# A change to a kernel

A Trainium2 kernel in raw Bass. Each change is traced through the code before it is run; then its result is given, and at the end why.

## The inputs

From the reference program:

~~~python
D_MODEL = 1024
BATCH = 1
SEQ = 512
DEPTH = 2
N_A_LAYERS = DEPTH // 2
N_B_LAYERS = DEPTH - N_A_LAYERS
SSM_EXPAND = 2
D_INNER = SSM_EXPAND * D_MODEL
SSM_HEAD_DIM = 64
SSM_HEADS = D_INNER // SSM_HEAD_DIM
SSM_GROUPS = 4
SSM_STATE = 128
CONV_WIDTH = 4
CHUNK = 256
CONV_DIM = D_INNER + 2 * SSM_GROUPS * SSM_STATE
SSM_IN_DIM = D_INNER + CONV_DIM + SSM_HEADS
MLA_HEADS = 16
QK_NOPE = 64
QK_ROPE = 32
V_HEAD = 64
Q_LORA = 384
KV_LORA = 256
ROPE_BASE = 10000.0
Q_BLOCK = 128
MLA_IN_DIM = Q_LORA + MLA_HEADS * V_HEAD
EPS = 1e-6
DEPTH_2 = 1
CHUNK_2 = 128
A_WIDTH = D_MODEL
A_HEADS = 8
A_HEAD_DIM = A_WIDTH // A_HEADS
B_WIDTH = D_MODEL
B_GROUPS = 16
B_GROUP_DIM = B_WIDTH // B_GROUPS
CONV_WIDTH_2 = 3
D_FF = ((8 * D_MODEL // 3 + 127) // 128) * 128
N_IN = 2 * A_WIDTH + 3 * B_WIDTH + 2 * D_MODEL
_drawn_inputs = setup_inputs
def setup_inputs(seed=0):
    out = dict(first_inputs(seed))
    for name, value in second_inputs(seed + 1).items():
        if name != "x":
            out[name + "_2"] = value
    return out
def setup_inputs(seed=0):
    import zlib
    import numpy as np
    out = dict(_drawn_inputs(seed))
    spreads = {}
    factors = {'g_pre': 3.906,
     'ssm_conv_b': 4.161,
     'ssm_g_out': 6.064,
     'kv_g_in': 8.0,
     'kv_g_latent': 8.0,
     'mla_g_q': 8.0,
     'g_final': 82.313,
     'sgu_norm_2': 100.375,
     'sgu_b_2': 92.041,
     'ffn2_norm_2': 20.116,
     'ssm_D': 2.926,
     'ffn1_norm_2': 8.0,
     'mix_norm_2': 3.879,
     'conv_w_2': 3.138,
     'w_proj_b_2': 3.172}
    for name, (base, spread) in spreads.items():
        noise = np.random.default_rng([zlib.crc32(name.encode()), seed]).standard_normal(out[name].shape)
        drawn = base * np.exp(spread * noise) if base else spread * noise
        out[name] = __import__('jax').numpy.asarray(drawn.astype(out[name].dtype))
    for name, factor in factors.items():
        out[name] = (out[name] * factor).astype(out[name].dtype)
    return out
~~~

## The kernel

This version passes the check below. Parts that the changes do not touch are left out, as marked.

~~~python
from contextlib import ExitStack
import numpy as np
import concourse.bass as bass
from concourse import mybir
F32 = mybir.dt.float32
F32R = mybir.dt.float32r
BF16 = mybir.dt.bfloat16
I32 = mybir.dt.int32
ACT = mybir.ActivationFunctionType
ALU = mybir.AluOpType
AX = mybir.AxisListType
D = 1024
S = 512
KT = D // 128
EPS = 1e-6
FT = 22
NR = 4
NS = 3
AHEAD = NS - 1
BIG = -3.0e38
SCALE = 96 ** -0.5
OFF = [0, 512, 896, 1152]
POFF = [0, 128, 384, 768]
TOFF = [0, 512, 1024, 896]
MLA_ORDER = [3, 4, 5, 6, 0, 1, 2, 7, 8, 9, 10]
VECS = [("g_pre0", 8), ("g_pre1", 8), ("conv_w", 96), ("conv_b", 24), ("ssm_D", 16), ("g_out", 16),
# ... lines 27 to 29 left out
def vec_columns():
    at, out = 0, {}
    for name, n in VECS:
        out[name] = (at, n)
        at += n
    return out, at
def conv_units(g):
    return [32 + g, 36 + g] + [16 + 4 * g + j for j in range(4)]
def pair_units():
    z, out = 0, []
    for g in range(4):
        rest = conv_units(g + 1) if g < 3 else []
        for j in range(4):
            mine = []
            for i in range(2):
                if rest and not (i == 1 and j % 2 == 1):
                    mine.append(rest.pop(0))
                else:
                    mine.append(z)
                    z += 1
            out.append(mine)
    return out
def unit_order():
    seq = [("ssm_in", 40)]
    seq += [("ssm_in", n) for n in conv_units(0)]
    for units in pair_units():
        seq += [("ssm_in", n) for n in units]
    seq += [("ssm_in", 14), ("ssm_in", 15)]
    seq += [("ssm_out_a", k) for k in range(8)]
    seq += [("ssm_out_b", n) for n in range(8)]
    seq += [("kv_down", k) for k in range(4)]
    seq += [("mla_in", n) for n in MLA_ORDER]
    seq += [("ukv_v", n) for n in range(2)]
    seq += [("qk", n) for n in range(8)]
    seq += [("mla_out", n) for n in range(8)]
    for f in ("ffn1", "ffn2"):
        for j in range(FT):
            seq += [(f + "_in", j), (f + "_in", FT + j)]
        seq += [(f + "_out", 3 * c + n) for c in range(8) for n in range(3)]
        if f == "ffn1":
            seq += [("mix_v", n) for n in range(8)]
            seq += [("mix_in", n) for n in range(8)]
            for j in range(8):
                seq += [("mix_in", 16 + j), ("mix_in", 24 + j), ("mix_in", 8 + j)]
            for j in range(8):
                seq += [("mix_in", 32 + j), ("proj_a", j), ("mix_in", 40 + j), ("proj_b", j)]
            seq += [("mix_out", n) for n in range(8)]
    return seq
def turn_pieces():
    rest, out = 2 * np.pi, []
    for _ in range(4):
        e = np.floor(np.log2(rest))
        c = np.floor(rest / 2.0 ** (e - 7)) * 2.0 ** (e - 7)
        out.append(float(c))
        rest -= c
    return out + [float(np.float32(rest))]
class Sem:
    def __init__(self, handle):
        self.handle = handle
        self.count = 0
class Queue:
    def __init__(self, sem):
        self.sem = sem
        self.steps = []
        self.met = {}
    def wait(self, *marks):
        for m in marks:
            if m is None:
                continue
            if isinstance(m, list):
                self.wait(*m)
                continue
            sem, value = m
            if self.met.get(sem, 0) < value:
                self.met[sem] = value
                self.steps.append(lambda e, s=sem.handle, v=value: e.wait_ge(s, v))
    def run(self, make, *marks, mark=True):
        self.wait(*marks)
        if not mark:
            self.steps.append(make)
            return None
        self.sem.count += 1
        self.steps.append(lambda e, s=self.sem.handle: make(e).then_inc(s, 1))
        return (self.sem, self.sem.count)
    def load(self, out, in_, sem, *marks):
        self.wait(*marks)
        sem.count += 16
        self.steps.append(lambda e: e.dma_start(out, in_).then_inc(sem.handle, 16))
        return (sem, sem.count)
    def now(self):
        return (self.sem, self.sem.count)
def build(nc, dr, out):
    top = ExitStack()
    with top:
        def sem(name):
            return Sem(top.enter_context(nc.semaphore(name)))
        def sb(name, shape, dt=F32, stack=top):
            return stack.enter_context(nc.sbuf_tensor(name, shape, dt))
        P = Queue(sem("s_pe"))
        A = Queue(sem("s_act"))
        V = Queue(sem("s_dve"))
        G = Queue(sem("s_pool"))
        L = Queue(sem("s_sp"))
        def mm(o, l, r, start, stop, *after, mark=False):
            return P.run(lambda e: e.matmul(o, l, r, start=start, stop=stop), *after, mark=mark)
        def flip(o, i, ident, *after, mark=False):
            return P.run(lambda e: e.transpose(o, i, ident), *after, mark=mark)
        def act(o, i, f, *after, **kw):
            return A.run(lambda e: e.activation(o, i, f, **kw), *after)
        def tt(o, a, b, op, *after):
            return V.run(lambda e: e.tensor_tensor(o, a, b, op), *after)
        def ts(o, a, s1, s2, op0, op1, *after):
            if s2 is None:
                return V.run(lambda e: e.tensor_scalar(o, a, s1, None, op0), *after)
            return V.run(lambda e: e.tensor_scalar(o, a, s1, s2, op0, op1), *after)
        def stt(o, a, s, b, op0, op1, *after):
            return V.run(lambda e: e.scalar_tensor_tensor(out=o, in0=a, scalar=s, in1=b, op0=op0, op1=op1), *after)
        def recip(o, a, *after):
            return V.run(lambda e: e.reciprocal(o, a), *after)
        def vcopy(o, a, *after):
            return V.run(lambda e: e.tensor_copy(o, a), *after)
# ... lines 151 to 153 left out
        XR = sb("XR", [128, KT, S], F32R)
        XL = sb("XL", [128, KT, S], F32R)
        H = sb("H", [128, KT, S])
        SQ = [sb(f"SQ{i}", [128, S]) for i in range(2)]
        DG = sb("DG", [128, 4, 128])
        ACC = sb("ACC", [128, S])
        TB = sb("TB", [128, S])
        RS = sb("RS", [128, S])
        cols, nv = vec_columns()
        vec = sb("vec", [128, nv])
        ident = sb("ident", [128, 128])
        ones = sb("ones", [128, 128])
        identb = sb("identb", [128, 128], BF16)
        mneg = sb("mneg", [128, 128], BF16)
        SV, SS, RN, RQ, RT, RP = [sb(n, [128, 4]) for n in ("SV", "SS", "RN", "RQ", "RT", "RP")]
        gain2 = sb("gain2", [128, KT])
        PB = [top.enter_context(nc.psum_tensor(f"pb{i}", [128, S], F32)) for i in range(8)]
        s_raw = [sem(f"s_raw{i}") for i in range(NR)]
        s_x = [sem(f"s_x{i}") for i in range(KT)]
        s_vec = sem("s_vec")
        s_misc = [sem(f"s_misc{i}") for i in range(4)]
        s_out = sem("s_out")
        def col(name, i=0):
            at = cols[name][0] + i
            return vec[:, at:at + 1]
        seq = unit_order()
        hi, lo, used = [], [], []
        asked = [0]
        def stream(i):
            for j in range(len(hi), min(i + AHEAD + 1, len(seq))):
                while asked[0] <= j:
                    fetch(asked[0])
                src = raw[j % NR][:, 0:width(j)]
                r, l = wr[j % NS][:, 0:width(j)], wl[j % NS][:, 0:width(j)]
                free = used[j - NS] if j >= NS else None
                hi.append(act(r, src, ACT.Copy, (s_raw[j % NR], 16 * (j // NR + 1)), free))
                lo.append(tt(l, src, r.bitcast(F32), ALU.subtract, hi[j]))
            while asked[0] < min(i + AHEAD + 1 + NR, len(seq)):
                fetch(asked[0])
        def width(j):
            return dr[seq[j][0]][seq[j][1]].shape[1]
        def fetch(j):
            name, n = seq[j]
            free = [hi[j - NR], lo[j - NR]] if j >= NR else None
            L.load(raw[j % NR][:, 0:width(j)], dr[name][n], s_raw[j % NR], free)
            asked[0] += 1
        def take(name, n):
            i = len(used)
            assert seq[i] == (name, n), (seq[i], name, n)
            stream(i)
            P.wait(lo[i])
            return wr[i % NS], wl[i % NS]
        def done(mark):
            used.append(mark)
        bank_free = [None] * 8
        class Ring:
            def __init__(self, ids):
                self.ids, self.at = ids, 0
            def next(self):
                b = self.ids[self.at % len(self.ids)]
                self.at += 1
                return b
        def open_bank(b):
            P.wait(bank_free[b])
            return PB[b]
        def three(o, wr_, wl_, xr, xl, first, last, mark=False):
            mm(o, wr_, xr, first, False)
            mm(o, wr_, xl, False, False)
            return mm(o, wl_, xr, False, last, mark=mark)
        later = []
        tile_no = [0]
        def defer(task, tiles=1):
            later.append((tile_no[0] + tiles, task))
        def catch_up(due=None):
            for entry in [t for t in later if due is None or t[0] <= due]:
                if entry in later:
                    later.remove(entry)
                    entry[1]()
        def tile_of(ring, name, n, xr, xl, k=KT, ready=None):
            tile_no[0] += 1
            b = ring.next()
            o = open_bank(b)
            r, l = take(name, n)
            for t in range(k):
                if t == k - 1:
                    catch_up(tile_no[0])
                if ready:
                    P.wait(ready[t])
                c = slice(128 * t, 128 * t + 128)
                m = three(o[:, :], r[:, c], l[:, c], xr[:, t, :], xl[:, t, :], t == 0, t == k - 1, mark=t == k - 1)
            done(m)
            return b, o, m
        def split(r, l, src, gain, *after):
            if gain is None:
                a = act(r, src, ACT.Copy, *after)
                return tt(l, src, r.bitcast(F32), ALU.subtract, a, *after)
            a = act(r, src, ACT.Copy, *after, scale=gain)
            return stt(l, src, gain, r.bitcast(F32), ALU.mult, ALU.subtract, a, *after)
        sq_free = [None, None]
        sq_due = [False, False]
        sq_at = [0]
        def sq_slot():
            i = sq_at[0] % 2
            sq_at[0] += 1
            if sq_due[i]:
                catch_up()
            assert not sq_due[i]
            sq_due[i] = True
            return i
        def token_sums(bank, at, tiles, marks):
            for i in range(4):
                for j, src in enumerate(tiles):
                    m = mm(PB[bank][:, at + i:at + i + 1], src[:, 128 * i:128 * i + 128], ones[:, 0:1], j == 0,
                           j == len(tiles) - 1, marks, mark=i == 3)
            return m
        def square_in(bank, src, j, tiles, *after):
            i = sq_slot()
            a = act(SQ[i][:, :], src, ACT.Square, sq_free[i], *after)
            got = [None]
            def task():
                if j == 0:
                    open_bank(bank)
                got[0] = sq_free[i] = token_sums(bank, 4 * j, [SQ[i]], [a])
                sq_due[i] = False
            defer(task, tiles)
            return got
        class Sums:
            def __init__(self, acc):
                self.acc, self.free, self.mark, self.held = acc, None, None, None
            def add(self, c, src, *after, gain=1.0):
                self.fold()
                if c == 0:
                    self.mark = act(self.acc[:, :], src, ACT.Square, self.free, *after, scale=gain)
                    return
                i = sq_slot()
                self.held = (i, act(SQ[i][:, :], src, ACT.Square, sq_free[i], *after, scale=gain))
            def fold(self):
                if self.held:
                    i, a = self.held
                    m = tt(self.acc[:, :], self.acc[:, :], SQ[i][:, :], ALU.add, a, self.mark)
                    sq_free[i] = self.mark = m
                    sq_due[i] = False
                    self.held = None
            def columns(self, bank, at):
                i, a = self.held
                self.held = None
                m = token_sums(bank, at, [self.acc, SQ[i]], [self.mark, a])
                self.free = sq_free[i] = m
                sq_due[i] = False
                return m
        S1, S2 = Sums(ACC), Sums(TB)
        def root(dst, src, n, *after):
            m = ts(SV[:, :], src, 1.0 / n, EPS, ALU.mult, ALU.add, V.now(), *after)
            m1 = act(SS[:, :], SV[:, :], ACT.Sqrt, m)
            m2 = recip(dst[:, :], SS[:, :], m1)
            m2 = stt(SS[:, :], dst[:, :], 1.0, dst[:, :], ALU.mult, ALU.mult, m2)
            m2 = stt(SS[:, :], SS[:, :], -0.5, SV[:, :], ALU.mult, ALU.mult, m2)
            return m, stt(dst[:, :], SS[:, :], 1.5, dst[:, :], ALU.add, ALU.mult, m2)
        dg = [None, False]
        def spread(bank, r4, mark, use):
            if dg[1]:
                catch_up()
            assert not dg[1]
            across = r4[:, :].unsqueeze(2).to_broadcast([128, 4, 128])
            d = tt(DG[:, :, :], ident[:, :].unsqueeze(1).to_broadcast([128, 4, 128]), across, ALU.mult, mark, dg[0])
            dg[1] = True
            def task():
                b = bank() if callable(bank) else bank
                o = open_bank(b)
                dg[0] = mm(o[:, :], ones[:, :], DG[:, :, :].rearrange("p a b -> p (a b)"), True, True, d, mark=True)
                dg[1] = False
                bank_free[b] = use(o, dg[0])
            defer(task)
        def norm_scale(bank, n, mark, r4, use, tiles=1, to=None):
            if tiles > 1:
                got = PB[bank][:, 0:4 * tiles].rearrange("p (t i) -> p i t", i=4)
                bank_free[bank] = mark = V.run(lambda e: e.tensor_reduce(RP[:, :], got, AX.X, ALU.add), mark, V.now())
                _, r = root(r4, RP[:, :], n, mark)
            else:
                bank_free[bank], r = root(r4, PB[bank][:, 0:4], n, mark)
            spread(bank if to is None else to, r4, r, use)
            return r
        by_token = [None]
        def residual_norm():
            got = [None]
            def use(o, m):
                got[0] = vcopy(RS[:, :], o[:, :], m, V.now())
                return got[0]
            def task():
                open_bank(3)
                by_token[0] = norm_scale(3, D, S1.columns(3, 0), RN, use)
            defer(task)
            return got
        ph = ExitStack()
        YN = sb("YN", [128, 16, S], F32, ph)
        SZ = [sb(f"SZ{i}", [128, S], F32, ph) for i in range(2)]
        ph2 = ExitStack()
        tri = sb("tri", [128, S], F32, ph2)
        pick = sb("pick", [64, 32], F32R, ph2)
        before = sb("before", [128, 128], F32, ph2)
        g0 = G.run(lambda e: e.memset(ident[:, :], 0.0))
        G.run(lambda e: e.memset(ones[:, :], 1.0))
        G.run(lambda e: e.memset(tri[:, :], 1.0))
        G.run(lambda e: e.memset(identb[:, :], 0.0))
        G.run(lambda e: e.memset(before[:, :], 0.0))
        G.run(lambda e: e.memset(mneg[:, :], 0.0))
        g0 = G.run(lambda e: e.memset(pick[:, :].bitcast(F32), 0.0), g0)
        G.run(lambda e: e.affine_select(out=ident[:, :], in_=ident[:, :], compare_op=ALU.not_equal, fill=1.0,
                                        base=0, pattern=[[-1, 128]], channel_multiplier=1), g0)
        G.run(lambda e: e.affine_select(out=identb[:, :], in_=identb[:, :], compare_op=ALU.not_equal, fill=1.0,
                                        base=0, pattern=[[-1, 128]], channel_multiplier=1))
        G.run(lambda e: e.affine_select(out=tri[:, :], in_=tri[:, :], compare_op=ALU.is_ge, fill=0.0,
                                        base=0, pattern=[[1, S]], channel_multiplier=-1))
        for d in (32, 64, 96):
            gt = G.run(lambda e, d=d: e.affine_select(out=before[:, :], in_=before[:, :], compare_op=ALU.not_equal,
                                                      fill=1.0, base=-d, pattern=[[1, 128]], channel_multiplier=-1),
# ... lines 370 to 383 left out
        U = [sb(f"U{i}", [128, S + 3], F32, ph2) for i in range(2)]
        CV = [sb(f"CV{i}", [128, S], F32, ph2) for i in range(2)]
        XD = sb("XD", [128, 4, 4, 128], F32, ph2)
        BC = sb("BC", [128, 2, S], F32, ph2)
        CB = [sb(f"CB{i}", [128, 1280], F32, ph2) for i in range(2)]
        LL = [sb(f"LL{i}", [128, 2, 1664], F32, ph2) for i in range(2)]
        CH = sb("CH", [64, S], F32R, ph2)
        HQ = sb("HQ", [128, 128], F32R, ph2)
        DT, T1, T2, T3, CM = [sb(n, [128, 128], F32, ph2) for n in ("DT", "T1", "T2", "T3", "CM")]
        DTT = sb("DTT", [128, 4, 32], F32, ph2)
        NCT = sb("NCT", [128, 4, 32], F32, ph2)
        CMT = sb("CMT", [128, 4, 32], F32, ph2)
        negA = sb("negA", [128, 1], F32, ph2)
        prior = sb("prior", [128, 1], F32, ph2)
        pads = [V.run(lambda e, u=u: e.memset(u[:, 0:3], 0.0)) for u in U]
        a2 = act(negA[:, :], col("A_log"), ACT.Exp)
        negm = ts(negA[:, :], negA[:, :], -1.0, None, ALU.mult, None, a2)
        xsp = [None] * KT
        stream(-AHEAD)
        for t in range(KT):
            xsp[t] = split(XR[:, t, :], XL[:, t, :], H[:, t, :], col("g_pre0", t), xin[t])
        stream(0)
        for t in range(KT):
            S1.add(t, H[:, t, :], xin[t])
        rs = residual_norm()
        ring = Ring([0, 1, 4, 5, 6])
        first = [tile_of(ring, "ssm_in", 40, XR, XL, ready=xsp)]
        early = conv_units(0)
        while rs[0] is None:
            first.append(tile_of(ring, "ssm_in", early[len(first) - 1], XR, XL))
        assert len(first) <= 5
        b, o, m = first.pop(0)
        for q in range(4):
            r = slice(32 * q, 32 * q + 32)
            c = slice(128 * q, 128 * q + 128)
            mq = tt(DT[r, :], o[r, c], RS[r, c], ALU.mult, m, rs)
        bank_free[b] = mq
        m = ts(DT[:, :], DT[:, :], col("dt_bias"), None, ALU.add, None, mq)
        m = stt(T1[:, :], DT[:, :], -1.0, DT[:, :], ALU.mult, ALU.max, m)
        a = act(T1[:, :], T1[:, :], ACT.Exp, m, scale=-1.0)
        m = ts(T2[:, :], T1[:, :], 2.0, None, ALU.add, None, a)
        m = recip(T3[:, :], T2[:, :], m)
        m = tt(T1[:, :], T1[:, :], T3[:, :], ALU.mult, m)
        m = tt(T2[:, :], T1[:, :], T1[:, :], ALU.mult, m)
        m = ts(T3[:, :], T2[:, :], 1.0 / 17, None, ALU.mult, None, m)
        for k in range(7, 0, -1):
            m = stt(T3[:, :], T3[:, :], 1.0 / (2 * k + 1), T2[:, :], ALU.add, ALU.mult, m)
        m = stt(T3[:, :], T3[:, :], 1.0, T1[:, :], ALU.add, ALU.mult, m)
        m = ts(DT[:, :], DT[:, :], 0.0, None, ALU.max, None, m)
        dtm = stt(DT[:, :], T3[:, :], 2.0, DT[:, :], ALU.mult, ALU.add, m)
        m = ts(T1[:, :], DT[:, :], negA[:, 0:1], None, ALU.mult, None, negm, dtm)
        m = V.run(lambda e: e.memset(T2[:, :], 1.0), m)
        scan = V.run(lambda e: e.tensor_tensor_scan(CM[:, :], T2[:, :], T1[:, :], 0.0, ALU.mult, ALU.add), m)
        dtt, nct, chm = [None], [None], [None]
        def whole_sums():
            o = open_bank(2)
            m = mm(o[:, 0:1], before[:, :], CM[:, 127:128], True, True, scan, consts, mark=True)
            m = vcopy(prior[:, :], o[:, 0:1], m)
            bank_free[2] = m
            m = ts(CM[:, :], CM[:, :], prior[:, 0:1], None, ALU.add, None, m)
            a = act(HQ[:, :], CM[:, :], ACT.Copy, m)
            mlo = tt(T1[:, :], CM[:, :], HQ[:, :].bitcast(F32), ALU.subtract, a)
            for q in range(4):
                r = slice(32 * q, 32 * q + 32)
                c = slice(128 * q, 128 * q + 128)
                a = act(CH[0:32, c], HQ[r, :].bitcast(F32), ACT.Copy, a)
                mlo = vcopy(CH[32:64, c], T1[r, :], mlo)
            chm[0] = [a, mlo]
            def by_token():
                o = open_bank(2)
                flip(o[:, 0:128], DT[:, :], ident[:, :], dtm)
                mt = flip(o[:, 128:256], CM[:, :], ident[:, :], m, mark=True)
                dtt[0] = vcopy(DTT[:, :, :].rearrange("p a b -> p (a b)"), o[:, 0:128], mt)
                vcopy(CMT[:, :, :].rearrange("p a b -> p (a b)"), o[:, 128:256], mt)
                nct[0] = ts(NCT[:, :, :].rearrange("p a b -> p (a b)"), o[:, 128:256], -1.0, None, ALU.mult, None, mt)
                bank_free[2] = nct[0]
            defer(by_token)
        defer(whole_sums, 2)
        at_u = [0]
        cv_free = [None, None]
        u_free = [None, None]
        def conv(n, dst, ch, *after):
            b, o, m = first.pop(0) if first else tile_of(ring, "ssm_in", n, XR, XL)
            i = at_u[0] % 2
            at_u[0] += 1
            u, c = U[i], CV[i][:, :]
            m = tt(u[:, 3:3 + S], o[:, :], RS[:, :], ALU.mult, m, rs, pads[i], u_free[i])
            bank_free[b] = m
            m = act(c, u[:, 0:S], ACT.Identity, m, cv_free[i], scale=col("conv_w", 4 * ch), bias=col("conv_b", ch))
            for k in range(1, 4):
                m = stt(c, u[:, k:k + S], col("conv_w", 4 * ch + k), c, ALU.mult, ALU.add, m)
            u_free[i] = m
            cv_free[i] = act(dst, c, ACT.Silu, m, *after)
            return cv_free[i]
        tring = Ring([2, 7])
        bc_free, cb_free, cbm = None, [None, None], [None] * 4
        bcm = [[], [], [], []]
        xd_free = [None] * 4
        xdm = [[None] * 4 for _ in range(4)]
        xm = [None] * 16
        def mix_matrix(g, blocks):
            nonlocal bc_free
            for k in blocks:
                n = S - 128 * k
                b = tring.next()
                o = open_bank(b)
                bc_free = mm(o[:, 0:n], BC[:, 0, 128 * k:128 * k + 128], BC[:, 1, 128 * k:S], True, True, bcm[g],
                             mark=True)
                cbm[g] = tt(CB[g % 2][:, OFF[k]:OFF[k] + n], o[:, 0:n], tri[:, 0:n], ALU.mult, bc_free, cb_free[g % 2],
                            consts)
                bank_free[b] = cbm[g]
        def to_tokens(g, j):
            t = 4 * g + j
            b = tring.next()
            o = open_bank(b)
            for i in range(4):
                m = flip(o[:, 128 * i:128 * i + 128], YN[:, t, 128 * i:128 * i + 128], ident[:, :], xm[t], mark=i == 3)
            h = 2 * t
            scale = DTT[:, :, h:h + 2].unsqueeze(3).to_broadcast([128, 4, 2, 64])
            m = tt(XD[:, :, j, :].rearrange("p s (a d) -> p s a d", a=2),
                   o[:, :].rearrange("p (s a d) -> p s a d", s=4, a=2), scale, ALU.mult, m, xd_free[j], dtt)
            bank_free[b] = m
            xdm[g][j] = m
        z_free = [None, None]
        yev = [None] * 16
        ynm = [None] * 16
        def unit(n):
            if n < 16:
                b, o, m = tile_of(ring, "ssm_in", n, XR, XL)
                i = n % 2
                assert yev[n] is not None
                m = tt(SZ[i][:, :], o[:, :], RS[:, :], ALU.mult, m, z_free[i])
                bank_free[b] = m
                a = act(SZ[i][:, :], SZ[i][:, :], ACT.Silu, m)
                yn = YN[:, n, :]
                m = tt(yn, yn, SZ[i][:, :], ALU.mult, a, yev[n])
                z_free[i] = m
                st = square_in(3, yn, n % 4, 2, m)
                if n % 4 == 3:
                    def use(o, m):
                        for t in range(n - 3, n + 1):
                            m = ynm[t] = stt(YN[:, t, :], YN[:, t, :], col("g_out", t), o[:, :], ALU.mult, ALU.mult, m)
                        return m
                    defer(lambda: norm_scale(3, 512, st, RN, use, tiles=4, to=tring.next), 2)
            elif n < 32:
                g, j = (n - 16) // 4, n % 4
                xm[n - 16] = conv(n, YN[:, n - 16, :], n - 16)
                defer(lambda: to_tokens(g, j), 2)
            else:
                g, j = n % 4, (n - 32) // 4
                bcm[g].append(conv(n, BC[:, j, :], n - 16, bc_free))
                if j == 1:
                    defer(lambda: mix_matrix(g, (0, 1)), 2)
                    defer(lambda: mix_matrix(g, (2, 3)), 3)
        for n in early:
            unit(n)
        ll_free = [None] * 2
        ring, cring = Ring([0, 1]), Ring([4, 5])
        units = pair_units()
        am = [None] * 32
        def decays(q):
            assert chm[0] and nct[0]
            P.wait(chm)
            for h in (2 * q, 2 * q + 1):
                w, free = LL[q % 2][:, h % 2, :], ll_free[q % 2]
                b = cring.next()
                o = open_bank(b)
                m = mm(o[:, :], pick[:, h:h + 1].to_broadcast([64, 128]), CH[:, :], True, True, mark=True)
                for k in range(4):
                    m1 = act(w[:, 512 * k:512 * k + 128], o[:, 128 * k:128 * k + 128], ACT.Relu, m, free, nct,
                             bias=CMT[:, k, h:h + 1], scale=-1.0)
                for k in range(3):
                    act(w[:, 512 * k + 128:512 * k + S - 128 * k], o[:, 128 * k + 128:S], ACT.Exp, m, free,
                        bias=NCT[:, k, h:h + 1])
                diag = w[:, 0:128]
                diag = bass.AP(diag.tensor, diag.offset, [diag.ap[0], [512, 4], [1, 128]])
                am[h] = bank_free[b] = act(diag, diag, ACT.Exp, m1, scale=-1.0)
        decays(0)
        for q in range(16):
# ... lines 563 to 574 left out
            assert xdm[g][j]
            y = open_bank(6)
            for h in (2 * q, 2 * q + 1):
                p = h % 2
# ... lines 579 to 583 left out
            xd_free[j] = m
            yev[q] = stt(YN[:, q, :], YN[:, q, :], col("ssm_D", q), y[:, :], ALU.mult, ALU.add, m)
            bank_free[6] = yev[q]
        fence = [m, V.now(), A.now()]
        ph2.close()
        ph2 = ExitStack()
        YR = sb("YR", [128, 16, S], F32R, ph2)
        YL = sb("YL", [128, 16, S], F32R, ph2)
# ... lines 592 to 594 left out
        def ysplit(t):
            ysp[t] = split(YR[:, t, :], YL[:, t, :], YN[:, t, :], None, ynm[t])
        tring = Ring([2])
        unit(14)
        ysplit(0)
        ysplit(1)
        unit(15)
        def after_residual(c, m, gain):
            S1.add(c, H[:, c, :], m)
            return split(XR[:, c, :], XL[:, c, :], H[:, c, :], gain, m) if gain is not None else None
        banks = [4, 5, 6, 7]
        for k in range(8):
            r, l = take("ssm_out_a", k)
            for t in (2 * k, 2 * k + 1):
# ... lines 609 to 611 left out
                for n in range(4):
                    if t == 0:
                        open_bank(banks[n])
                    c = slice(512 * (t % 2) + 128 * n, 512 * (t % 2) + 128 * n + 128)
                    m = three(PB[banks[n]][:, :], r[:, c], l[:, c], YR[:, t, :], YL[:, t, :], t == 0, t == 15, mark=True)
# ... lines 617 to 619 left out
        for n in range(4):
            m1 = tt(H[:, n, :], H[:, n, :], PB[banks[n]][:, :], ALU.add, m)
            bank_free[banks[n]] = m1
            xsp[n] = after_residual(n, m1, col("kv_g_in", n))
        X, Kk, C = [SZ[1][:, 128 * i:128 * i + 128] for i in range(3)]
        posl = A.load(X.bitcast(I32), dr["positions"], s_misc[0], z_free[1])
        MAGIC = 12582912.0
        pi = float(np.float32(np.pi)) - 2e-7
        def rotary():
            V.run(lambda e: e.memset(TB[0:64, :], 1.0))
            m = vcopy(X, X.bitcast(I32), posl)
            m = ts(X, X, col("inv"), None, ALU.mult, None, m)
            for scale in (65536.0, 1.0):
                m = ts(Kk, X, 1.0 / (2 * np.pi * scale), MAGIC, ALU.mult, ALU.add, m)
                m = ts(Kk, Kk, MAGIC, None, ALU.subtract, None, m)
                yield
                for c in turn_pieces():
                    m = stt(X, Kk, -c * scale, X, ALU.mult, ALU.add, m)
                yield
            m = ts(X, X, pi, -pi, ALU.min, ALU.max, m)
            m1 = stt(C, X, -1.0, X, ALU.mult, ALU.max, m)
            m1 = ts(C, C, -1.0, float(np.pi / 2), ALU.mult, ALU.add, m1)
            act(X, X, ACT.Sin, m1)
            a = act(C, C, ACT.Sin)
            yield
            a = ts(X, X, col("sign"), None, ALU.mult, None, a)
            for q in range(4):
                r = slice(32 * q, 32 * q + 32)
# ... lines 648 to 653 left out
        for n in range(4, 8):
            b = ring.next()
            o = open_bank(b)
            for u in range(2):
                r, l = take("ssm_out_b", 2 * (n - 4) + u)
# ... lines 659 to 662 left out
                done(m)
                tbm = next(pieces, None) or tbm
            m1 = tt(H[:, n, :], H[:, n, :], o[:, :], ALU.add, m)
            bank_free[b] = m1
            xsp[n] = after_residual(n, m1, col("kv_g_in", n))
        ph2.close()
        ph.close()
        ph = ExitStack()
        CQ = sb("CQ", [128, 2, 3, S], F32R, ph)
        CK = sb("CK", [128, 2, 2, S], F32R, ph)
        SG = sb("SG", [128, 8, S], F32, ph)
        VT = sb("VT", [128, 4, 1024], F32, ph)
        QT = [sb(f"QT{i}", [96, S], F32, ph) for i in range(4)]
        KH = [sb(f"KH{i}", [96, S], F32, ph) for i in range(4)]
        PP = [sb(f"PP{i}", [128, 1280], F32, ph) for i in range(3)]
        PT = [sb(f"PT{i}", [128, 1280], F32, ph) for i in range(2)]
        TQ = sb("TQ", [128, S], F32, ph)
        RK = sb("RK", [128, S], F32, ph)
        Q2 = [sb(f"Q2{i}", [96, S], F32, ph) for i in range(2)]
        OT = sb("OT", [128, S], F32, ph)
        st4 = [sb(f"st4{i}", [128, 4, 4], F32, ph) for i in range(3)]
        craw = [PP[0][:, 0:512], PP[0][:, 512:1024], PP[1][:, 0:512], PP[1][:, 512:1024], PP[2][:, 0:512]]
        rs = residual_norm()
        banks = [0, 1, 2]
        for k in range(4):
            r, l = take("kv_down", k)
            for t in (2 * k, 2 * k + 1):
                P.wait(xsp[t])
                for n in range(3):
                    if t == 0:
                        open_bank(banks[n])
                    if t == 7 and n == 2:
                        catch_up()
# ... lines 696 to 701 left out
        for t in range(KT):
            xsp[t] = split(XR[:, t, :], XL[:, t, :], H[:, t, :], col("g_pre1", t), xsp[t][0])
        cks, rk, krm = [None], [None], [None]
        def latent():
            A.wait(fence)
            V.wait(fence)
            for n in range(2):
                m = tt(craw[n], PB[n][:, :], RS[:, :], ALU.mult, kvd, rs)
                bank_free[n] = m
                st = square_in(7, craw[n], n, 2, m)
                cks[0] = split(CK[:, 0, n, :], CK[:, 1, n, :], craw[n], col("kv_g_latent", n), m)
            m = tt(TQ[64:128, :], TB[64:128, :], RS[64:128, :], ALU.mult, tbm, rs)
            m1 = tt(KH[0][64:96, :], PB[2][64:96, :], TQ[64:96, :], ALU.mult, m)
            m1 = tt(Q2[0][64:96, :], PB[2][96:128, :], TQ[96:128, :], ALU.mult, m1)
            bank_free[2] = m1
            m = tt(KH[0][64:96, :], KH[0][64:96, :], Q2[0][64:96, :], ALU.add, m1)
            for i in range(1, 4):
                krm[0] = vcopy(KH[i][64:96, :], KH[0][64:96, :], m)
            def use(o, m):
                rk[0] = vcopy(RK[:, :], o[:, :], m)
                return rk[0]
            def latent_norm():
                rt[0] = norm_scale(7, 256, st, RT, use, tiles=2)
            defer(latent_norm, 2)
        rt = [None]
        tq = [None]
        defer(latent)
        ring = Ring([4, 5, 6, 0, 1])
        for n in MLA_ORDER:
            b, o, m = tile_of(ring, "mla_in", n, XR, XL, ready=xsp)
            if n < 3:
                m = tt(craw[2 + n], o[:, :], RS[:, :], ALU.mult, m, rs)
                bank_free[b] = m
                stq = square_in(3, craw[2 + n], n, 2, m)
                cqs = split(CQ[:, 0, n, :], CQ[:, 1, n, :], craw[2 + n], col("g_q", n), m)
            else:
                m = tt(SG[:, n - 3, :], o[:, :], RS[:, :], ALU.mult, m)
                bank_free[b] = m
                sgm = act(SG[:, n - 3, :], SG[:, n - 3, :], ACT.Silu, m)
            if n == 2:
                def use(o, m):
                    tq[0] = tt(TQ[:, :], o[:, :], TB[:, :], ALU.mult, m, krm)
                    return tq[0]
                defer(lambda: norm_scale(3, 384, stq, RQ, use, tiles=3), 2)
        P.wait(cks)
        for hf in range(2):
            r, l = take("ukv_v", hf)
            for i in range(4):
                b = ring.next()
                o = open_bank(b)
                tk = slice(128 * i, 128 * i + 128)
                for t in range(2):
# ... lines 754 to 756 left out
                    m = mm(o[:, :], CK[:, 1, t, tk], r[:, c], False, t == 1, mark=t == 1)
                vtm = act(VT[:, i, 512 * hf:512 * hf + 512], o[:, :], ACT.Copy, m, rt, scale=RT[:, i:i + 1])
                bank_free[b] = vtm
            done(m)
# ... lines 761 to 766 left out
        def project_q(pr, p):
            r, l = half
            h = 2 * pr + p
            b = ring.next()
            o = open_bank(b)
            for t in range(3):
                c = slice(384 * p + 128 * t, 384 * p + 128 * t + 128)
# ... lines 774 to 782 left out
        def project_k(pr):
            r, l = half
            b = ring.next()
            o = open_bank(b)
            for t in range(2):
                c = slice(768 + 128 * t, 896 + 128 * t)
                m = three(o[:, :], r[:, c], l[:, c], CK[:, 0, t, :], CK[:, 1, t, :], t == 0, t == 1, mark=t == 1)
            for p in range(2):
                h = 2 * pr + p
                km[h] = tt(KH[h % 4][0:64, :], o[64 * p:64 * p + 64, :], RK[64 * p:64 * p + 64, :], ALU.mult, m, rk,
                           k_free[h % 4], krm)
            bank_free[b] = km[h]
        def project(pr, p):
            if p == 0:
                half[:] = take("qk", pr)
                project_q(pr, 0)
                project_k(pr)
            else:
                project_q(pr, 1)
        SB = [(3, 384), (4, 0), (3, 0), (2, 0)]
        em, pm = [None] * 16, [None] * 16
        def scores(h):
# ... lines 805 to 808 left out
            for i in (3, 2, 0, 1):
                b, at = SB[i]
                if at == 0:
                    open_bank(b)
                n = 128 * (i + 1)
                mm(PB[b][:, at:at + n], q[:, 128 * i:128 * i + 128], kh[:, 0:n], True, False)
# ... lines 815 to 817 left out
            for i in (3, 2, 0, 1):
                b, at = SB[i]
                n = 128 * (i + 1)
                m = V.run(lambda e, i=i, b=b, at=at, n=n: e.tensor_reduce(sm[:, 0, i:i + 1], PB[b][:, at:at + n], AX.X,
                                                                           ALU.max), sc[0] if b == 3 else sc[i],
                          pm[h - 3] if h >= 3 else None)
            m = ts(sm[:, 1, :], sm[:, 0, :], -SCALE, None, ALU.mult, None, m, pp_free[h % 3])
            for i in (3, 2, 0, 1):
                b, at = SB[i]
                n = 128 * (i + 1)
                a = act(pp[:, POFF[i]:POFF[i] + n], PB[b][:, at:at + n], ACT.Exp, m, pp_free[h % 3],
                        bias=sm[:, 1, i:i + 1], scale=SCALE, accum_out=sm[:, 2, i:i + 1])
                if (b, at) != (3, 0):
                    bank_free[b] = a
            em[h] = a
        def weigh(h):
            pp, sm = PP[h % 3], st4[h % 3]
            m = recip(sm[:, 3, :], sm[:, 2, :], em[h])
            for i in range(4):
                c = slice(POFF[i], POFF[i] + 128 * (i + 1))
                pm[h] = ts(pp[:, c], pp[:, c], sm[:, 3, i:i + 1], None, ALU.mult, None, m)
        def turn(h, b, at, k, mark):
            pp = PP[h % 3]
            for i in range(k, 4):
                m = flip(PB[b][:, at + 128 * (i - k):at + 128 * (i - k) + 128],
                         pp[:, POFF[i] + 128 * k:POFF[i] + 128 * k + 128], ident[:, :], mark=mark and i == 3)
            return m
        pte = [None, None]
        def turn_first(h):
            pt = PT[h % 2]
            P.wait(pm[h])
            open_bank(5)
            m = turn(h, 5, 0, 0, True)
            e0 = act(pt[:, 0:512], PB[5][:, :], ACT.Copy, m, pt_free[h % 2])
            bank_free[5] = e0
            open_bank(6)
            turn(h, 6, 0, 1, False)
            m = turn(h, 6, 384, 3, True)
# ... lines 856 to 858 left out
        def values(h):
            pt = PT[h % 2]
            e0, e1 = pte
            open_bank(5)
            m = turn(h, 5, 0, 2, True)
            pp_free[h % 3] = m
            e2 = act(pt[:, 1024:1280], PB[5][:, 0:256], ACT.Copy, m)
            bank_free[5] = e2
            if h % 2 == 0:
                open_bank(7)
            rows = slice(64 * (h % 2), 64 * (h % 2) + 64)
            for k, e in ((0, e0), (1, e1), (3, e1), (2, e2)):
# ... lines 871 to 898 left out
        for n in range(8):
# ... lines 900 to 902 left out
            S1.add(n, H[:, n, :], m)
            S2.add(n, H[:, n, :], m, gain=col("g_final", n))
            fin.append(m)
        lastm = P.now()
        for n in range(8):
            xsp[n] = split(XR[:, n, :], XL[:, n, :], H[:, n, :], gain2[:, n:n + 1], fin[n], lastm if n == 0 else None)
        ph.close()
        rs = [None]
        def two_norms():
            open_bank(3)
            m = S1.columns(3, 0)
            m = S2.columns(3, 4)
            _, r1 = root(RN, PB[3][:, 0:4], D, m)
            m = tt(RP[:, :], RN[:, :], RN[:, :], ALU.mult, r1)
            m = tt(RP[:, :], RP[:, :], PB[3][:, 4:8], ALU.mult, m)
# ... lines 918 to 920 left out
            def use_both(o, m):
                rs[0] = vcopy(RS[:, :], o[:, :], m, V.now())
                spread(3, RN, r1, use_first)
                return rs[0]
            def use_first(o, m):
                for n in range(KT):
                    m = stt(H[:, n, :], H[:, n, :], col("g_final", n), o[:, :], ALU.mult, ALU.mult, m, xsp[n])
                return m
            spread(3, RQ, both, use_both)
        defer(two_norms, 2)
        def ffn(name, next_gain, rs):
            ph = ExitStack()
            HR = sb(name + "HR", [128, FT, S], F32R, ph)
            HL = sb(name + "HL", [128, FT, S], F32R, ph)
            GA = [sb(f"{name}GA{i}", [128, S], F32, ph) for i in range(2)]
            UP = [sb(f"{name}UP{i}", [128, S], F32, ph) for i in range(2)]
# ... lines 937 to 982 left out
        rs = residual_norm()
        ph = ExitStack()
        YA = sb("YA", [128, 2, 8, S], F32R, ph)
        ph2 = ExitStack()
        VG = sb("VG", [128, 4, 1024], F32, ph2)
        UG = sb("UG", [128, 8, S], F32, ph2)
        BB = sb("BB", [128, 1024], F32, ph2)
        WS = sb("WS", [128, 8, 128], F32, ph2)
# ... lines 991 to 1027 left out
        _, m = root(RT, vr[:, :], D, m)
# ... lines 1029 to 1058 left out
        YB = sb("YB", [128, 2, 8, S], F32R, ph)
        MG = sb("MG", [128, 2, 8, S], F32R, ph)
        C1 = TB
        TP = [sb(f"TP{i}", [128, S + 2], F32, ph) for i in range(2)]
        CW = [sb("CW", [128, S], F32, ph), ACC]
# ... lines 1064 to 1119 left out
        rs = residual_norm()
        ffn("ffn2", lambda c: None, rs)
        def finish(o, m):
            for n in range(KT):
                r = stt(H[:, n, :], H[:, n, :], col("final_norm", n), o[:, :], ALU.mult, ALU.mult, m)
                stored.append(L.load(out[n], H[:, n, :], s_out, r))
            return r
# ... lines 1127 to 1134 left out
        def _(e):
            for step in L.steps:
                step(e)
        @block.scalar
        def _(e):
            for step in A.steps:
                step(e)
        @block.vector
        def _(e):
            for step in V.steps:
                step(e)
        @block.gpsimd
        def _(e):
            for step in G.steps:
                step(e)
        @block.tensor
        def _(e):
            for step in P.steps:
                step(e)
def lhs_tiles(w, cols):
    k = w.shape[0] // 128
    w = w[:, cols].reshape(k, 128, -1, 128)
    return np.ascontiguousarray(w.transpose(2, 1, 0, 3)).reshape(w.shape[2], 128, k * 128)
def rows_of(w, width):
    k = w.shape[0] // 256
    w = w.reshape(k, 2, 128, w.shape[1] // width, width)
    return np.ascontiguousarray(w.transpose(3, 0, 2, 1, 4)).reshape(-1, 128, 2 * width)
def lay_out(inputs):
# ... lines 1163 to 1165 left out
    dtc = np.tile(np.arange(5120, 5152), 4)
# ... lines 1167 to 1196 left out
    def fold(a):
        return a.reshape(-1, 128).T
    freq = np.arange(16, dtype=np.float32) * np.float32(2)
    inv = np.tile(np.float32(10000.0) ** (-freq / np.float32(32)), 8)
    sign = np.tile(np.repeat(np.float32([-1.0, 1.0]), 16), 4)
    parts = {
# ... lines 1203 to 1210 left out
        "dt_bias": np.tile(z["ssm_dt_bias"][0], 4)[:, None], "A_log": np.tile(z["ssm_A_log"][0], 4)[:, None],
# ... lines 1212 to 1215 left out
def program(nc, f):
    dr = {}
    for n, a in f.items():
        dt = I32 if n == "positions" else F32
        dr[n] = nc.dram_tensor("in_" + n, a.shape, dt, kind="ExternalInput").ap()
    out = nc.dram_tensor("out_0", (8, 128, 512), F32, kind="ExternalOutput").ap()
    for n in ("ffn1_out", "ffn2_out"):
        dr[n] = Units(dr[n])
    dr["sgu_b"] = dr["sgu_b"].to_broadcast([128, 1024])
    build(nc, dr, out)
class Units:
    def __init__(self, ap):
        self.ap = ap
    def __getitem__(self, n):
        return self.ap[n // 3][:, 1024 * (n % 3):min(1024 * (n % 3) + 1024, 2816)]
def kernel(**inputs):
    import concourse.bacc as _bacc
    from concourse.bass_utils import run_bass_kernel_spmd as _run
    f = lay_out(inputs)
    nc = _bacc.Bacc("TRN2", target_bir_lowering=False, num_devices=1)
    program(nc, f)
    r = _run(nc, [{"in_" + n: a for n, a in f.items()}], core_ids=[0])
    got = r.results[0]["out_0"]
    return np.ascontiguousarray(got.reshape(1024, 512).T).reshape(1, 512, 1024)
~~~

## The check

Each version is built for the chip and then run in the instruction-level simulator with its race detector on. The run must end, and the outputs must be finite and agree with the reference within bounds. A version can fail by a data race, a semaphore race, a deadlock, NaN or inf, wrong values, a read of memory that it has not written, or a refusal by the build. The simulator fills memory that was never written with NaN and refuses most reads of bytes that still belong to an earlier tile.

## Change 1, to the kernel above

~~~diff
--- before.py
+++ after.py
@@ -179,6 +179,12 @@
         seq = unit_order()
         hi, lo, used = [], [], []
         asked = [0]
+        hooks = []
+        def next_slot():
+            todo = hooks[:]
+            del hooks[:]
+            for step in todo:
+                step()
         def stream(i):
             for j in range(len(hi), min(i + AHEAD + 1, len(seq))):
                 while asked[0] <= j:
@@ -187,6 +193,7 @@
                 r, l = wr[j % NS][:, 0:width(j)], wl[j % NS][:, 0:width(j)]
                 free = used[j - NS] if j >= NS else None
                 hi.append(act(r, src, ACT.Copy, (s_raw[j % NR], 16 * (j // NR + 1)), free))
+                next_slot()
                 lo.append(tt(l, src, r.bitcast(F32), ALU.subtract, hi[j]))
             while asked[0] < min(i + AHEAD + 1 + NR, len(seq)):
                 fetch(asked[0])
@@ -334,7 +341,7 @@
             spread(bank if to is None else to, r4, r, use)
             return r
         by_token = [None]
-        def residual_norm():
+        def residual_norm(tiles=1):
             got = [None]
             def use(o, m):
                 got[0] = vcopy(RS[:, :], o[:, :], m, V.now())
@@ -342,7 +349,7 @@
             def task():
                 open_bank(3)
                 by_token[0] = norm_scale(3, D, S1.columns(3, 0), RN, use)
-            defer(task)
+            defer(task, tiles)
             return got
         ph = ExitStack()
         YN = sb("YN", [128, 16, S], F32, ph)
@@ -405,7 +412,7 @@
         stream(0)
         for t in range(KT):
             S1.add(t, H[:, t, :], xin[t])
-        rs = residual_norm()
+        rs = residual_norm(2)
         ring = Ring([0, 1, 4, 5, 6])
         first = [tile_of(ring, "ssm_in", 40, XR, XL, ready=xsp)]
         early = conv_units(0)
@@ -436,10 +443,10 @@
         scan = V.run(lambda e: e.tensor_tensor_scan(CM[:, :], T2[:, :], T1[:, :], 0.0, ALU.mult, ALU.add), m)
         dtt, nct, chm = [None], [None], [None]
         def whole_sums():
-            o = open_bank(2)
+            o = open_bank(3)
             m = mm(o[:, 0:1], before[:, :], CM[:, 127:128], True, True, scan, consts, mark=True)
             m = vcopy(prior[:, :], o[:, 0:1], m)
-            bank_free[2] = m
+            bank_free[3] = m
             m = ts(CM[:, :], CM[:, :], prior[:, 0:1], None, ALU.add, None, m)
             a = act(HQ[:, :], CM[:, :], ACT.Copy, m)
             mlo = tt(T1[:, :], CM[:, :], HQ[:, :].bitcast(F32), ALU.subtract, a)
@@ -450,37 +457,39 @@
                 mlo = vcopy(CH[32:64, c], T1[r, :], mlo)
             chm[0] = [a, mlo]
             def by_token():
-                o = open_bank(2)
+                o = open_bank(3)
                 flip(o[:, 0:128], DT[:, :], ident[:, :], dtm)
                 mt = flip(o[:, 128:256], CM[:, :], ident[:, :], m, mark=True)
                 dtt[0] = vcopy(DTT[:, :, :].rearrange("p a b -> p (a b)"), o[:, 0:128], mt)
                 vcopy(CMT[:, :, :].rearrange("p a b -> p (a b)"), o[:, 128:256], mt)
                 nct[0] = ts(NCT[:, :, :].rearrange("p a b -> p (a b)"), o[:, 128:256], -1.0, None, ALU.mult, None, mt)
-                bank_free[2] = nct[0]
+                bank_free[3] = nct[0]
             defer(by_token)
         defer(whole_sums, 2)
         at_u = [0]
         cv_free = [None, None]
         u_free = [None, None]
-        def conv(n, dst, ch, *after):
+        def conv(n, dst, ch, got, *after):
             b, o, m = first.pop(0) if first else tile_of(ring, "ssm_in", n, XR, XL)
             i = at_u[0] % 2
             at_u[0] += 1
             u, c = U[i], CV[i][:, :]
             m = tt(u[:, 3:3 + S], o[:, :], RS[:, :], ALU.mult, m, rs, pads[i], u_free[i])
             bank_free[b] = m
-            m = act(c, u[:, 0:S], ACT.Identity, m, cv_free[i], scale=col("conv_w", 4 * ch), bias=col("conv_b", ch))
+            m = ts(c, u[:, 0:S], col("conv_w", 4 * ch), col("conv_b", ch), ALU.mult, ALU.add, m, cv_free[i])
             for k in range(1, 4):
                 m = stt(c, u[:, k:k + S], col("conv_w", 4 * ch + k), c, ALU.mult, ALU.add, m)
             u_free[i] = m
-            cv_free[i] = act(dst, c, ACT.Silu, m, *after)
-            return cv_free[i]
+            def gate():
+                cv_free[i] = act(dst, c, ACT.Silu, m, *after)
+                got.append(cv_free[i])
+            hooks.append(gate)
         tring = Ring([2, 7])
         bc_free, cb_free, cbm = None, [None, None], [None] * 4
         bcm = [[], [], [], []]
         xd_free = [None] * 4
         xdm = [[None] * 4 for _ in range(4)]
-        xm = [None] * 16
+        xm = [[] for _ in range(16)]
         def mix_matrix(g, blocks):
             nonlocal bc_free
             for k in blocks:
@@ -493,6 +502,9 @@
                             consts)
                 bank_free[b] = cbm[g]
         def to_tokens(g, j):
+            if dtt[0] is None:
+                defer(lambda: to_tokens(g, j))
+                return
             t = 4 * g + j
             b = tring.next()
             o = open_bank(b)
@@ -516,22 +528,24 @@
                 bank_free[b] = m
                 a = act(SZ[i][:, :], SZ[i][:, :], ACT.Silu, m)
                 yn = YN[:, n, :]
-                m = tt(yn, yn, SZ[i][:, :], ALU.mult, a, yev[n])
-                z_free[i] = m
-                st = square_in(3, yn, n % 4, 2, m)
-                if n % 4 == 3:
-                    def use(o, m):
-                        for t in range(n - 3, n + 1):
-                            m = ynm[t] = stt(YN[:, t, :], YN[:, t, :], col("g_out", t), o[:, :], ALU.mult, ALU.mult, m)
-                        return m
-                    defer(lambda: norm_scale(3, 512, st, RN, use, tiles=4, to=tring.next), 2)
+                def gate():
+                    m = tt(yn, yn, SZ[i][:, :], ALU.mult, a, yev[n])
+                    z_free[i] = m
+                    st = square_in(3, yn, n % 4, 2, m)
+                    if n % 4 == 3:
+                        defer(lambda: norm_scale(3, 512, st, RN, use, tiles=4, to=tring.next), 2)
+                def use(o, m):
+                    for t in range(n - 3, n + 1):
+                        m = ynm[t] = stt(YN[:, t, :], YN[:, t, :], col("g_out", t), o[:, :], ALU.mult, ALU.mult, m)
+                    return m
+                hooks.append(gate)
             elif n < 32:
                 g, j = (n - 16) // 4, n % 4
-                xm[n - 16] = conv(n, YN[:, n - 16, :], n - 16)
+                conv(n, YN[:, n - 16, :], n - 16, xm[n - 16])
                 defer(lambda: to_tokens(g, j), 2)
             else:
                 g, j = n % 4, (n - 32) // 4
-                bcm[g].append(conv(n, BC[:, j, :], n - 16, bc_free))
+                conv(n, BC[:, j, :], n - 16, bcm[g], bc_free)
                 if j == 1:
                     defer(lambda: mix_matrix(g, (0, 1)), 2)
                     defer(lambda: mix_matrix(g, (2, 3)), 3)
~~~

### Trace

1. The diff, in order.
- `hooks` and `next_slot()` are added. `stream` calls `next_slot()` after each `hi` act and before the matching `lo` tt.
- `residual_norm(tiles=1)` gains a delay, and the first call uses 2.
- `whole_sums` and `by_token` move from PSUM bank 2 to bank 3.
- `conv` does tap 0 with `ts` on Vector. Its Silu becomes a hooked `gate` appending to `got`.
- `xm` becomes a list of lists.
- `to_tokens` re-defers itself while `dtt[0]` is None.
- In z units, the gating tt, the square and the norm defer move into a hook.
- Callers pass `xm[n - 16]` and `bcm[g]`.

2. Start-up by hand. The norm task is due at tile 2. Tile 1 (unit 40) runs nothing. Tile 2 (unit 32) runs the norm, and `spread` defers to 3. Tile 3 (unit 36) runs `use`, which fills `rs[0]`. So `first` has three entries on banks 0, 1, 4, and `assert len(first) <= 5` holds. S1's held SQ slot waits one tile longer, and no other square is requested meanwhile.

3. Can the popped early convs overrun CV? Unit 32 takes CV[0] and unit 36 takes CV[1], with no stream between, so two gates are pending. Unit 16 calls `tile_of` first. Its `take` reaches `next_slot()`, both gates run, and `cv_free[0]` is set before `ts(c, ..., m, cv_free[i])` is built. With a third popped tile that wait would have been None, but there are only two. Every later conv takes a tile first, so at most one gate is outstanding.

4. Legality of the new `ts`: SBUF in and out, fp32, two [128,1] fp32 pointer scalars from `vec`. The Trainium skill's Vector page requires two such scalars to share a dtype, and they do. It reads `u[:, 0:S]` after the tt mark `m`, and that tt waited `pads[i]`. The later `stt` taps read the same `vec` tile on Vector, as did `dt_bias` before them. `u_free[i]` still names the last tap, which follows the moved read.

5. Can a consumer see an empty list, which would give no wait? Unit 36 ends at tile 3 and both BC gates run in tile 4's stream. `mix_matrix(0,(0,1))` is due at 5 and blocks (2,3) at 6, so `bcm[0]` has two marks. Unit 16 ends at tile 4, its gate runs in tile 5, and `to_tokens(0,0)` is due at 6. In general the gate runs at T+1 and the reader is due at T+2.

6. `whole_sums` is deferred at tile 3, due 5; `by_token` is due 6. At tile 6 `to_tokens(0,0)` stands ahead of `by_token`, finds `dtt[0]` None and re-defers to 7. `catch_up` iterates over a snapshot, so this does not loop. At tile 7 (unit 19) `to_tokens(0,1)` and `(0,0)` both run: `xm[1]` was filled at tile 6 and `dtt` is set. `chm` and `nct` exist before `decays(0)`.

7. Bank 3: its earlier user is the RS spread at tile 3, recorded through `bank_free[3]`. `open_bank(3)` waits for it, the prior copy releases the bank, and `by_token` opens it again. The last Vector read, `nct[0]`, becomes `bank_free[3]`; earlier reads precede it in the Vector FIFO. The first z square comes from unit 0, in pair 1 or later, and opens the bank at j == 0. Banks 2 and 7 then belong to `tring` alone.

8. BC reuse: unit 33 is called at tile 7 or later, after blocks (2,3) ran at 6. The `bc_free` argument therefore holds the last reader's mark, and the delayed Silu waits for it through `after`. XD reuse still waits `xd_free[j]`; for example unit 22 is the second tile of pair 2, and its transpose is due in the second tile of pair 3, after pair 2's release.

9. Z hooks: SZ[i] is rewritten two z units later, after the gate set `z_free[i]`. `use` is a local defined after `gate` but before any hook call, so the closure resolves. `posl` waits `z_free[1]`, which unit 15's gate sets during `take("ssm_out_a", 0)`, before the `A.load` is formed.

10. Does the square slot assertion fire when z units are consecutive? Write Tn for the tile of unit n. Gate 5 runs at T6, its sum due T8. Gate 7 runs in T8's stream, before T8's `catch_up(T8)`, so slot 1 is still due. `sq_slot` calls `catch_up()`, which runs sums 5 and 6 and clears both slots. Gate 9 at T10 flushes sum 7, norm 7, sum 8 in that order; sum 8 opens bank 3 behind the norm's reduce. Gates 11 and 13 repeat this. `st` is filled before its norm in every flush, since the sum was deferred first. All conv tasks are finished by T6, so no flush pulls `to_tokens` ahead of its gate.

11. End of phase: gate 13 at T14 flushes norm 11; its spread runs at T15 on the new `Ring([2])`, opened through `bank_free[2]`. Gate 15 runs in the first `ssm_out_a` take. It flushes sums 13 and 14, then leaves sum 15 and norm 15 pending. The passing code left sums 14 and 15 and the norm, needing the same number of rounds. The catch-up positions near lines 609 to 619 are left out, but they follow that take. The hook pending at `ph2.close()` is gate 13, which touches only SZ, YN and SQ, none in `ph2`.

12. Deadlock: hooks emit only waits on marks already created, and each queue follows emission order. A flush inside a `take` puts PE sums behind ACT squares already queued. Those squares precede the new `hi`, whose wait is on an earlier `used` mark. No cycle can form, and no new semaphore or shared increment appears.

13. Arithmetic: `c = u*w0 + b` equals the former Identity activation, and the gating products are unchanged. No new buffer is added.

14. Weighing: nothing was found that is met on any schedule. The riskiest new access is tap 0 overwriting CV[i] while its hooked Silu may be unissued; the `next_slot()` in the third early conv's `stream` closes it, with only two popped tiles. A clean run is forecast, with residual doubt over the omitted pair-loop and catch-up lines.

Verdict before the run: it passes the check (chance of passing: 88 in 100).

### Result

The version passed the check.

## Why change 1 passed

A near version read memory that it had not written, or went out of bounds:

~~~text
RuntimeError: Attempt to read data for sbuf tensor DTT (id: 60) accessed memory that's uninitialized
~~~

From that version to this one:

~~~diff
--- before.py
+++ after.py
@@ -503,4 +503,7 @@
                 bank_free[b] = cbm[g]
         def to_tokens(g, j):
+            if dtt[0] is None:
+                defer(lambda: to_tokens(g, j))
+                return
             t = 4 * g + j
             b = tring.next()
~~~

The tightest place is the first use of `DTT`. With `residual_norm(2)`, the norm task runs at tile 2 and the RS spread at tile 3. `defer(whole_sums, 2)` is then issued at tile 3 and falls due at 5, and the `by_token` it defers falls due at 6.

Unit 16 is tile 4, so `to_tokens(0, 0)` is also due at 6. It was deferred earlier, so it stands ahead of `by_token` in `later`. At that moment `dtt` is `[None]`, which `Queue.wait` skips. The multiply reading `DTT[:, :, h:h + 2]` would enter the Vector queue before the copy that fills `DTT`.

The guard `if dtt[0] is None:` re-defers the call to tile 7. `by_token` still runs in tile 6's round, since `catch_up` walks a snapshot. The later multiply therefore carries a real `dtt` mark. The near version differs only by this guard, and its message names an uninitialized read of `DTT`. The message names no instruction, but the guard acts only on a call made while `dtt[0]` is None, and by the count above that is `to_tokens(0, 0)` at tile 6 alone.

Before the change no guard was needed: the spread ran at tile 2, `whole_sums` at 4 and `by_token` at 5, one tile before `to_tokens(0, 0)`. The deciding rule comes from the code: deferred tasks run in list order, and a None mark adds no wait.

The trace in hindsight. The forecast was right. Step 6 decided it: it placed `to_tokens(0,0)` ahead of `by_token` at tile 6 and closed the case with the re-defer to 7.

Step 10 is false in "slot 1 is still due". `S1.add` takes seven slots for tiles 1 to 7, so gate n uses slot (7 + n) % 2, and gates 5 and 7 both use slot 0. The flush it describes still happens.

Step 14 named the CV[i] overwrite as riskiest; the near run shows the `DTT` order was at least as exposed.

Step 11 rested partly on left-out catch-up lines, and step 8 on the left-out pair loop. The pass settles those doubts for the check only; a chip run is not run.

To carry over. When a change delays the start of a chain of deferred tasks, recount the due tile and the list position of each producer against its first consumer, and check what a mark that is still None does to the wait.
